# A change to a kernel

A Trainium2 kernel in raw Bass. Each change is traced through the code before it is run; then its result is given, and at the end why.

## The inputs

From the reference program:

~~~python
D_MODEL = 1024
BATCH = 1
SEQ = 1024
DEPTH = 1
DEC_BATCH = 8
DEC_SEQ = 1
PAST_LEN = 1024
PAGE_SIZE = 128
HEAD_DIM = 64
H_A = 8
KV_A = 2
G_A = H_A // KV_A
H_B = 8
WINDOW_A = 128
DILATIONS = ((128, 1), (512, 4), (2048, 16))
WINDOW_B = 2048
BLOCK = 128
BAND = 128
ROT_DIM = HEAD_DIM // 4
ROPE_THETA = 500000.0
Q_A = H_A * HEAD_DIM
K_A = KV_A * HEAD_DIM
Q_B = H_B * HEAD_DIM
D_MIX = Q_A + Q_B
D_IN = Q_A + 2 * K_A + 3 * Q_B
SPLITS = (Q_A, Q_A + K_A, Q_A + 2 * K_A, Q_A + 2 * K_A + Q_B, Q_A + 2 * K_A + 2 * Q_B)
PEER_HEADS = 8
PEER_QDIM = 256
N_KEYS = 128
N_EXPERTS = N_KEYS * N_KEYS
PEER_TOPK = 16
PEER_CHUNK = 128
EPS = 1e-6
kernel_name = 'hymba_swa_sink_dilated_peer_step'
_drawn_inputs = setup_inputs
def setup_inputs(seed: int = 0) -> dict:
    key = jax.random.key(seed)
    ks = jax.random.split(key, 17)
    nrm = lambda k, shape, scale: scale * jax.random.normal(k, shape, jnp.float32)
    w_a_buf = min(WINDOW_A, PAST_LEN)
    w_b_buf = min(WINDOW_B, PAST_LEN)
    return {
        'x_prompt': nrm(ks[0], (BATCH, SEQ, D_MODEL), 1.0),
        'x_sample': nrm(ks[1], (DEC_BATCH, DEC_SEQ, D_MODEL), 1.0),
        'cache_swa_kv': nrm(ks[2], (DEPTH, DEC_BATCH, w_a_buf, 2, KV_A, HEAD_DIM), 1.0),
        'cache_dil_kv': nrm(ks[3], (DEPTH, DEC_BATCH, w_b_buf, 2, H_B, HEAD_DIM), 1.0),
        'attn_norm': 1.0 + nrm(ks[4], (DEPTH, D_MODEL), 0.02),
        'w_in': nrm(ks[5], (DEPTH, D_MODEL, D_IN), D_MODEL ** -0.5),
        'sinks': nrm(ks[6], (DEPTH, H_A), 0.5),
        'out_norm_a': 1.0 + nrm(ks[7], (DEPTH, Q_A), 0.02),
        'out_norm_b': 1.0 + nrm(ks[8], (DEPTH, Q_B), 0.02),
        'w_out': nrm(ks[9], (DEPTH, D_MIX, D_MODEL), D_MIX ** -0.5),
        'ffn_norm': 1.0 + nrm(ks[10], (DEPTH, D_MODEL), 0.02),
        'peer_w_q': nrm(ks[11], (DEPTH, D_MODEL, PEER_HEADS * PEER_QDIM), D_MODEL ** -0.5),
        'peer_sub_keys': nrm(ks[12], (DEPTH, PEER_HEADS, 2, N_KEYS, PEER_QDIM // 2), (PEER_QDIM // 2) ** -0.5),
        'peer_u': nrm(ks[13], (DEPTH, N_EXPERTS, D_MODEL), D_MODEL ** -0.5),
        'peer_v': nrm(ks[14], (DEPTH, N_EXPERTS, D_MODEL), PEER_HEADS ** -0.5),
        'final_norm': 1.0 + nrm(ks[15], (D_MODEL,), 0.02),
    }
def setup_inputs(seed=0):
    import zlib
    import numpy as np
    out = dict(_drawn_inputs(seed))
    spreads = {}
    factors = {'sinks': 6.324,
     'out_norm_a': 10.429,
     'out_norm_b': 10.375,
     'ffn_norm': 10.481,
     'final_norm': 8.112}
    for name, (base, spread) in spreads.items():
        noise = np.random.default_rng([zlib.crc32(name.encode()), seed]).standard_normal(out[name].shape)
        drawn = base * np.exp(spread * noise) if base else spread * noise
        out[name] = jnp.asarray(drawn.astype(out[name].dtype))
    for name, factor in factors.items():
        out[name] = (out[name] * factor).astype(out[name].dtype)
    return out
~~~

## The kernel

This version passes the check below. Parts that the changes do not touch are left out, as marked.

~~~python
from contextlib import ExitStack
import concourse.bass as bass
from concourse import mybir
F32 = mybir.dt.float32
U32 = mybir.dt.uint32
I32 = mybir.dt.int32
ALU = mybir.AluOpType
ACT = mybir.ActivationFunctionType
AX_X = mybir.AxisListType.X
P = 128
D = 1024
NT = 8
NS = 8
KD = D // P
# ... lines 15 to 27 left out
IN_GROUPS = ((0,), (1, 2), (3, 4), (5, 6), (7, SAMPLE))
GROUPS = IN_GROUPS
ORDER = tuple(t for g in GROUPS for t in g)
OI = {t: i for i, t in enumerate(ORDER)}
# ... lines 32 to 35 left out
PLACE_IN_GROUP = {t: s for g in GROUPS for s, t in enumerate(g)}
GROUP_OF = {t: g for g, group in enumerate(GROUPS) for t in group}
IN_OF = {t: g for g, group in enumerate(IN_GROUPS) for t in group}
# ... lines 39 to 49 left out
W_AT = {x: (b, i) for b in range(2) for i, x in enumerate(W_LOADS[b])}
def rows_of(t):
    return NS if t == SAMPLE else P
def bands_of(group):
    prompt = tuple(t for t in group if t != SAMPLE)
    out = [(0, prompt)]
    if SAMPLE in group:
        out.append((len(prompt), (SAMPLE,)))
    return out
def projection_stages(g):
    items = [(c, t) for c in CHUNKS for t in IN_GROUPS[g]]
    out = []
    for i in range(len(items) + 3):
        if i < len(items):
            c, t = items[i]
            if c == "kva":
                out.append(("xg", t, 0, 0, 0.0, 1.3))
            out.append(("z", c, t, 0, 7.0 if c != "kva" else 3.8, 0.0))
        if 1 <= i <= len(items):
            c, t = items[i - 1]
            out.append(("ze", c, t, 0 if i < len(items) else 2, 0.0, 0.0 if c == "vb" else 1.6))
        if 3 <= i and items[i - 3][0] != "vb" and items[i - 3][1] != SAMPLE:
            out.append(("zv", *items[i - 3], 0, 0.0, 0.0))
        if 2 <= i <= len(items) + 1 and items[i - 2][0] != "vb" and items[i - 2][1] != SAMPLE:
            out.append(("zt", *items[i - 2], 0 if i < len(items) else 1, 1.7, 0.0))
    return out
def attention_stages(t):
    blocks = t + 1
    out = []
    if t == 0:
        for a in range(HEADS + 1):
            if a < HEADS:
                out += [("s", t, a, 0, 0.8, 0.0), ("sm", t, a, 0, 0.0, 2.0), ("se", t, a, 0, 0.0, 0.0)]
# ... lines 83 to 85 left out
    else:
        for a in range(HEADS):
            out += [("s", t, a, 0, 0.5 + 0.22 * blocks, 0.0), ("sm", t, a, 1, 0.0, 1.2 + 0.14 * blocks),
# ... lines 89 to 92 left out
def norm_stages(t):
    return [("n1", t, 0, 0, 0.0, 0.0), ("n2", t, 0, 1, 0.0, 3.0), ("n3", t, 0, 1, 0.0, 0.0),
            ("nt", t, 0, 1, 3.2, 0.0), ("ng", t, 0, 1, 0.0, 0.0)]
# ... lines 96 to 104 left out
def output_stages(g):
    first = [[("o", t, 0, 0, 7.0, 0.0), ("o", t, 1, 0, 7.0, 0.0)] for t in GROUPS[g]]
    out = list(first[0])
    for i, t in enumerate(GROUPS[g]):
        after = first[i + 1] if i + 1 < len(first) else [None, None]
        out += [("ox", t, 0, 2, 0.0, 1.3), after[0], ("os", t, 0, 1, 0.0, 0.0), ("on", t, 0, 1, 0.0, 3.0), after[1],
                ("oh", t, 0, 0, 0.0, 1.4), ("ht", t, 0, 1, 3.2, 0.0), ("hv", t, 0, 1, 0.0, 0.0)]
    return [s for s in out if s]
def ranking_stages(g):
# ... lines 114 to 122 left out
    def ranks(h):
        out = []
        for s, tiles in bands_of(group):
            for t in tiles:
                out += [("r0", g, h, 0, 0.0, 3.3, t), ("r1", g, h, 0, 0.0, 2.2, t)]
            out += [("r2", g, h, 0, 0.0, 1.9, tiles), ("r3", g, h, 0, 0.0, 2.0, tiles)]
        return out + [("ge", g, h, 0, 0.0, 0.0), ("gd", g, h, 1, 0.0, 0.9)]
    out = scores(0)
    for h in range(HEADS):
        one, other = ranks(h), scores(h + 1) if h + 1 < HEADS else []
        while one or other:
            if len(one) >= len(other):
                out.append(one.pop(0))
            else:
                out.append(other.pop(0))
    return out
PHASES = (
# ... lines 140 to 163 left out
def section_of(p):
    last = pick_u(p - 1) if p else None
    if last is None:
        return None
    if last[0] == "s":
        return ("s", 0) if last[1] == NS - 1 else None
    return ("f", last[1] // TOPK) if last[1] % TOPK == TOPK - 1 else None
# ... lines 171 to 179 left out
def times_of(s):
    kind, a, b = s[:3]
    sample = SAMPLE in (a, b) if kind in ("ze", "z") else a == SAMPLE
    n = a + 1 if kind in ("s", "sm", "se", "p", "pe", "v") else 0
    first = n == 1
    group = GROUPS[a] if kind in ("q", "qe", "k", "ke", "ge", "gd") else ()
    if kind == "z":
        return (("PE", 3.8 if a == "kva" else 7.2),)
    if kind == "ze":
        return (("ACT", 0.7),) + ((("DVE", 1.7),) if a != "vb" else ())
    if kind == "o":
        return (("PE", 7.2),)
    if kind == "r0":
        return (("DVE", 3.4),)
    return {
        "xg": (("DVE", 1.4 if a else 3.0),), "zt": (("PE", 0.5 if a == "kva" else 1.8),),
        "zv": (("ACT", 0.35 if a == "kva" else 0.65),),
        "s": (("PE", 0.8 if first else 0.6 + 0.25 * n),), "sm": (("DVE", 1.9 if first else 1.3 + 0.14 * n),),
        "se": (("ACT", 1.4 if first else 1.3 + 0.12 * n),), "p": (("PE", 0.9 if first else 0.8 + 0.4 * n),),
        "pe": (("ACT", 0.5 if first else 0.9 + 0.12 * n),), "v": (("PE", 0.7 if first else 0.7 + 0.3 * n),),
        "vd": (("DVE", 0.6),), "vo": (("ACT", 0.6),),
        "n1": (("ACT", 1.5),), "n2": (("DVE", 2.9),), "n3": (("ACT", 1.3),), "nt": (("PE", 3.3),), "ng": (("ACT", 2.4),),
        "ox": (("DVE", 1.35),), "os": (("ACT", 1.3),), "on": (("DVE", 2.9),), "oh": (("DVE", 1.4),),
        "ht": (("PE", 3.3),), "hv": (("ACT", 1.3),),
        "q": (("PE", 3.4 if len(group) == 1 else 4.0),), "qe": (("ACT", 0.36),), "k": (("PE", 0.45 * len(group)),),
        "ke": (("ACT", 0.4),), "r1": (("DVE", 2.4),), "r2": (("DVE", 2.0),), "r3": (("DVE", 2.1),),
        "ge": (("ACT", 0.3),), "gd": (("DVE", 0.9),),
        "sin": (("DVE", 2.2),), "smul": (("DVE", 2.7 if b == 0 else 1.6),), "ssc": (("PE", 1.6),),
        "ssm": (("DVE", 2.6),), "sse": (("ACT", 1.2),), "ssd": (("DVE", 1.5),), "spr": (("PE", 1.5),),
        "spe": (("ACT", 1.0),), "spv": (("PE", 2.4),), "sod": (("DVE", 2.0),), "sfo": (("PE", 1.8),),
        "so": (("DVE", 1.3),), "sx": (("DVE", 0.3), ("PE", 0.6)), "sy": (("DVE", 0.4),),
    }[kind]
def merged(queues):
    queues = [list(q) for q in queues]
    def work(q):
        return sum(time for s in q for _, time in times_of(s))
    total = [work(q) for q in queues]
    out = []
    while any(queues):
        i = max((i for i, q in enumerate(queues) if q), key=lambda i: work(queues[i]) / total[i])
        out.append(queues[i].pop(0))
    return out
BASE = [s for phase in PHASES for s in merged(phase)]
AT = {s[:3] + tuple(s[6:7]): n for n, s in enumerate(BASE)}
def inputs_of(n):
    s = BASE[n]
    kind, a, b = s[:3]
    def at(*key):
        return [AT[key]] if key in AT else []
    def last(*kinds):
        return [m for m in range(n) if BASE[m][0] in kinds][-1:]
    def items(k, back):
        before = [m for m in range(n) if BASE[m][0] == k]
        return before[-back:-back + 1] if back > 1 else before[-1:]
    two = 2 if kind in ("s", "sm", "p", "pe", "v", "vd") and a == 0 else 1
    if kind == "z":
        return at("xg", b, 0) + last("ze") + last("sm") + last("ox")
    if kind == "ze":
        return at("z", a, b) + last("zt") + (last("s") if b > 1 else [])
    if kind == "zt":
        return at("ze", a, b) + items("zv", 2) + last("pe") + last("hv") + last("ng")
    if kind == "zv":
        return at("zt", a, b) + (last("s") if b > 1 else [])
    if kind == "s":
        return (last("zv") + last("ze") if b == 0 else []) + items("sm", two) + items("vo", two) + last("ox")
    if kind == "sm":
        return at("s", a, b) + items("p", two) + (last("z") + last("nt") + last("ht") if b == 0 else [])
    if kind == "se":
        return at("sm", a, b)
    if kind == "p":
        return at("se", a, b) + items("pe", two) + (last("zv") + last("hv") + last("ng") if b == 0 else [])
    if kind == "pe":
        return at("p", a, b) + items("v", two) + (last("z") if b == 0 else [])
    if kind == "v":
        return at("pe", a, b) + items("vo", two)
    if kind == "vd":
        return at("se", a, b) + items("vo", two)
    if kind == "vo":
        return at("v", a, b) + at("vd", a, b)
    if kind == "q":
        return last("hv") + last("ke") + last("vo")
    if kind == "qe":
        return at("q", a, b) + last("k")
    if kind == "k":
        return at("qe", a, b)
    if kind == "ke":
        return at("k", a, b) + [m for m in range(n) if BASE[m][0] == "r0"][-len(GROUPS[a]) - 1:-len(GROUPS[a])]
    if kind == "r0":
        return at("ke", a, 2 * b + 1)
    if kind == "ge":
        return last("r1")
    if kind == "gd":
# ... lines 272 to 278 stand in the diff
        "sfo": last("sod"), "so": last("sfo"), "sx": last("gd") + last("ke"), "sy": last("sx"),
    }.get(kind, [])
def weights_of(n):
    s = BASE[n]
    if s[0] == "z" and s[2] == IN_GROUPS[IN_OF[s[2]]][0]:
        chunk = ("in", IN_OF[s[2]], s[1])
    elif s[0] == "o" and s[1] == GROUPS[GROUP_OF[s[1]]][0]:
        chunk = ("out", GROUP_OF[s[1]], s[2])
    elif s[0] == "q" and s[2] % 4 == 0:
        chunk = ("q", s[1], s[2] // 4)
    else:
        return None
    b, i = W_AT[chunk]
# ... lines 292 to 300 left out
HOP = 0.15
PACE = 2.9
class Planner:
    def __init__(self):
# ... lines 305 to 307 left out
        self.parts = {e: [(n, i, time) for n, s in enumerate(BASE) for i, (on, time) in enumerate(times_of(s)) if on == e]
                      for e in ENGINES}
        self.inputs = [inputs_of(n) for n in range(len(BASE))]
        self.weights = [weights_of(n) for n in range(len(BASE))]
        self.frees = set(self.weights)
        self.base = dict.fromkeys(ENGINES, 0)
        self.part_end, self.begins = {}, {}
        self.given = {}
        for n, s in enumerate(BASE):
            if s[0] == "r3":
# ... lines 318 to 328 left out
        for k in "uv":
            line = [g for g in self.gathers if g[0] == k]
            self.nth.update({g: line[i - (RU if k == "u" else RV)] if i >= (RU if k == "u" else RV) else None
                             for i, g in enumerate(line)})
        self.others = []
        self.deadlines()
    def transfers_of(self, n):
        s = BASE[n]
        if s[0] == "ht":
# ... lines 338 to 347 left out
    def deadlines(self):
        self.by = []
        cost = [sum(time for on, time in times_of(s) if on != "ACT") for s in BASE]
        marks = [(self.given[0, 0], 0)]
        for t in ORDER[1:]:
            p = [p for p in range(PLACES) if pick_u(p) is not None and tile_of(pick_u(p)) == t][0]
            n = self.given[t, 0]
            if n > marks[-1][0]:
                marks.append((n, max(p - 10, 1)))
# ... lines 357 to 359 left out
        while i + 1 < len(marks):
            j = max(range(i + 1, len(marks)), key=lambda j: (total[j] - total[i]) / (marks[j][1] - marks[i][1]))
            done = 0.0
            for n in range(marks[i][0] + 1, marks[j][0] + 1):
                done += cost[n]
                self.by.append(marks[i][1] + (marks[j][1] - marks[i][1]) * done / (total[j] - total[i]))
            i = j
        self.by += [PLACES] * (len(BASE) - len(self.by))
        for n, p in marks[1:]:
            reach = {n: 0.0}
            for m in range(n, -1, -1):
                if m in reach:
                    own = sum(time + HOP for _, time in times_of(BASE[m]))
                    for k in self.inputs[m]:
                        reach[k] = max(reach.get(k, 0.0), reach[m] + own)
# ... lines 375 to 395 left out
    def ready_stage(self, e):
        if self.base[e] == len(self.parts[e]):
            return None
        n, i, _ = self.parts[e][self.base[e]]
        if i:
            return self.part_end[n, i - 1] + HOP if (n, i - 1) in self.part_end else None
        ready = 0.0
        for m in self.inputs[n]:
            key = (m, len(times_of(BASE[m])) - 1)
            if key not in self.part_end:
                return None
            ready = max(ready, self.part_end[key] + HOP)
        m = self.weights[n]
        if m is not None:
# ... lines 410 to 415 stand in the diff
        return ("s", 0) if pick[0] == "s" else ("f", pick[1] // TOPK)
    def ready_pick(self, e):
        while self.pick[e] < len(self.picks[e]):
            kind, p, _ = self.picks[e][self.pick[e]]
            if kind == "dot":
                return self.landed.get(("u", p))
            if kind == "arg":
                need = ("gd", ("g", p[1] // HEADS, p[1] % HEADS)) if p[0] == "f" else None
                if need:
                    n = self.given[need[1]]
                    return self.part_end.get((n, 0))
                return 0.0
            if kind == "tanh":
                return self.ends.get(("arg", p))
            if kind == "gate":
                return self.ends.get(("tanh", p))
            if kind == "fsum":
                last = max((q for q in self.on_pe if self.on_pe[q] and OI[tile_of(pick_v(q))] <= OI[p]), default=None)
                return 0.0 if last is None else self.ends.get(("weigh", last))
            if kind == "fsq":
                return self.ends.get(("fsum", p))
            if kind == "fscale":
                return self.ends.get(("fsq", p))
            if kind == "frows":
                return 0.0
            gate = self.ends.get(("gate", self.section_at(p)))
# ... lines 442 to 462 left out
    def load(self, e, p):
        out = 0.0
        for kind, q, time in self.picks[e][self.pick[e]:self.pick[e] + 40]:
# ... lines 466 to 468 left out
            if kind == "weigh" and self.on_pe.get(q) != (e == "PE"):
# ... lines 470 to 475 left out
    def send(self):
# ... lines 477 to 479 left out
        ready = self.pool
        if k == "u":
# ... lines 482 to 484 left out
            key = (n, len(times_of(BASE[n])) - 1)
            if key not in self.part_end:
                return False
            ready = max(ready, self.part_end[key] + HOP)
        older = self.nth[g]
        if older is not None:
            done = self.ends.get(("dot" if k == "u" else "weigh", older[1]))
            if done is None:
                return False
            ready = max(ready, done + HOP)
        self.pool = ready + 1.15
        if k == "u" and p % 40 == 20 and p < 160:
            self.others.append((ready, 11.0))
        for job in sorted(j for j in self.others if j[0] <= ready):
            self.dma = max(self.dma, job[0]) + job[1]
            self.others.remove(job)
        self.dma = max(self.dma, ready + 1.3) + 1.42
        self.landed[g] = self.dma + 1.6
        self.sent += 1
        if k == "v":
            at = self.landed[g]
            pe, dve = max(self.free["PE"], at - 6.0) + self.load("PE", p), max(self.free["DVE"], at - 6.0) + self.load("DVE", p)
            self.on_pe[p] = pick_v(p)[0] == "s" or pe + 0.6 <= dve
        return True
    def plan(self):
        while True:
# ... lines 511 to 513 left out
            for e in ENGINES:
                stage, pick = self.ready_stage(e), self.ready_pick(e)
                now = self.free[e]
                if stage is None and pick is None:
                    continue
                first = None
                if stage is not None:
                    n = self.parts[e][self.base[e]][0]
                    first = (max(now, stage), 0 if self.by[n] <= self.place() else 2, "stage")
                if pick is not None:
                    at = max(now, pick)
                    other = (at, 1, "pick")
# ... lines 526 to 530 left out
            (at, _, what), e = best
            if what == "stage":
                n, i, time = self.parts[e][self.base[e]]
                self.base[e] += 1
                self.begins.setdefault(n, at)
                self.part_end[n, i] = self.free[e] = at + time
                if i + 1 == len(times_of(BASE[n])):
                    us = self.transfers_of(n) + (5.6 if n in self.frees else 0.0)
                    if us:
                        self.others.append((at + time + 0.5, us))
                self.order[e].append(("stage", n))
            else:
                kind, p, time = self.picks[e][self.pick[e]]
                self.pick[e] += 1
                self.ends[kind, p] = at + time + HOP
                self.free[e] = at + time
                self.order[e].append((kind, p))
        assert self.sent == len(self.gathers) and all(self.base[e] == len(self.parts[e]) for e in ENGINES)
        assert all(self.pick[e] == len(self.picks[e]) for e in ENGINES) or True
        return self.on_pe
    def place(self):
        for kind, p, _ in self.picks["DVE"][self.pick["DVE"]:]:
            if kind in ("dot", "weigh"):
                return p
        return PLACES
    def engine_order(self, e):
        out, n = [], 0
        for kind, x in self.order[e]:
            if kind == "stage":
                out += [("stage", BASE[m]) for m in range(n, x + 1)]
                n = x + 1
            else:
# ... lines 563 to 572 stand in the diff
            at.append((latest, 1, p, ("place", p)))
# ... lines 574 to 582 stand in the diff
ZT = {x: i for i, x in enumerate(x for x in Z_ITEMS if x[0] != "vb" and x[1] != SAMPLE)}
# ... lines 584 to 590 stand in the diff
X_LOADS = (("sq", 0), ("sq", 1), ("sq", 2), ("o", 0), ("sq", 3), ("sq", 4), ("o", 1), ("o", 2), ("sq", 5), ("sq", 6),
           ("o", 3), ("o", 4), ("sq", 7), ("sq", SAMPLE), ("o", 5), ("o", 6), ("o", 7), ("o", SAMPLE))
XL = {x: i for i, x in enumerate(X_LOADS)}
U_ENTRY, U_FREE = {}, []
V_ENTRY, V_FREE = {}, []
_dots = _pe = _dve = 0
for _p in range(PLACES):
    if pick_u(_p) is not None:
        _dots += 1
        U_ENTRY[_p] = len(U_FREE)
        U_FREE += [_dots] * (2 if pick_u(_p)[0] == "s" else 1)
    if pick_v(_p) is not None:
        V_ENTRY[_p] = len(V_FREE)
        if ON_PE[_p]:
            _pe += 1
            V_FREE.append(("pe", _pe))
        else:
            _dve += 1
            V_FREE.append(("dve", _dve))
PE_PLACES = [p for p in range(PLACES) if ON_PE.get(p)]
PE_ORD = {p: i for i, p in enumerate(PE_PLACES)}
# ... lines 612 to 615 left out
def pe_through(t):
    upto = [p for p in PE_PLACES if OI[tile_of(pick_v(p))] <= OI[t]]
    return len(upto), sum(tile_of(pick_v(p)) == t for p in upto)
DIAGS = [p for p in PE_PLACES if pick_v(p)[0] == "f"]
DIAG_ORD = {p: i for i, p in enumerate(DIAGS)}
def build(nc, x_all, xT_all, cache_swa, cache_dil, w_in, sinks, w_out, w_q, keys, peer_u, peer_v, ident, gain_cols,
          ffn_gain, final_gain, rope_cs, mask_b, mask_a, mask_sb, mask_sa, iota16, eye8, eye_tok, head_mask, h_rows,
          y_p, y_s, swa_p, dil_p, swa_s, dil_s):
    with ExitStack() as ctx:
# ... lines 625 to 633 left out
        def scratch(name, shape):
            return nc.dram_tensor(name, shape, F32, kind="Internal").ap()
        qT_scr = scratch("qT_scr", (NT, P, KD * P))
        x2_scr = scratch("x2_scr", (NT * P + NS, D))
        h_scr = scratch("h_scr", (NT * P + NS, D))
        zS_scr = scratch("zS_scr", (NS, D_IN))
        KTB = sb("KTB", [P, 4, D])
        VB = sb("VB", [P, NT, 512])
        kTA = sb("kTA", [P, D])
        vA = sb("vA", [P, NT, P])
        u_ring = sb("u_ring", [P, RU, D])
        v_ring = sb("v_ring", [P, RV, D])
# ... lines 646 to 648 left out
        S = sb("S", [P, D + 256])
        PT = sb("PT", [P, 10, P])
        o_all = sb("o_all", [P, D])
        xbuf = sb("xbuf", [P, D])
        accs = sb("accs", [P, 2, D])
        hb = sb("hb", [P, 2, D])
        maskB = sb("maskB", [P, D])
        maskA = sb("maskA", [P, 256])
        hgain = sb("hgain", [P, D])
        fgain = sb("fgain", [P, D])
# ... lines 659 to 718 left out
        xT_flat = {t: T[:, IN_OF[t] % 2, IN_GROUPS[IN_OF[t]].index(t) * D:(IN_GROUPS[IN_OF[t]].index(t) + 1) * D]
# ... lines 720 to 722 left out
        hT = [T[:, g % 2, 0:KD * width_of(group)].rearrange("p (k n) -> p k n", k=KD)
              for g, group in enumerate(GROUPS)]
        def columns(t):
            return slice(P * PLACE_IN_GROUP[t], P * PLACE_IN_GROUP[t] + rows_of(t))
# ... lines 727 to 733 left out
        s_newq = xbuf[0:8, :].rearrange("p (s n) -> p s n", s=2)
        s_mB, s_mA = xbuf[0:64, 0:264], xbuf[0:64, 264:400]
        s_hm = xbuf[0:64, 512:1024]
# ... lines 737 to 746 left out
        acc = pb("acc", [P, D])
        pS = pb("pS", [P, D])
        pT = pb("pT", [P, D])
# ... lines 750 to 760 left out
        x2_out = [sem(f"x2_out{t}") for t in range(NT + 1)]
        h_out = [sem(f"h_out{t}") for t in range(NT + 1)]
# ... lines 763 to 843 left out
        def _(sp):
            def load_weights(b, i):
                kind, g, part = W_LOADS[b][i]
                if i:
# ... lines 848 to 850 left out
                    elif was == "out":
                        sp.wait_ge(o_mm, 2 * (OI[GROUPS[wg][-1]] + 1))
# ... lines 853 to 864 left out
            for b in range(2):
                for i in range(len(W_LOADS[b]) - 1):
                    kind, g, part = W_LOADS[b][i]
                    if W_LOADS[b][i + 1] == ("out", 4, 0):
                        at = ("sfo", 0, 0)
                    elif kind == "in":
                        at = ("z", part, IN_GROUPS[g][-1])
                    elif kind == "out":
                        at = ("o", GROUPS[g][-1], 1)
                    else:
                        at = ("q", g, 4 * part + 3)
                    next_load.setdefault(at, []).append((b, i + 1))
            def load_xT(t):
                sp.dma_start(xT_flat[t], xT_all[:, D * t:D * t + KD * rows_of(t)]).then_inc(xT_in[t], 16)
            def load_x(kind, t):
                i = XL[kind, t]
                if i:
                    was, wt = X_LOADS[i - 1]
                    if was == "sq":
                        sp.wait_ge(x_sq, IN_ORDER.index(wt) + 1)
                    else:
                        sp.wait_ge(o_h, OI[wt] + 1)
                        sp.wait_ge(x2_out[wt], 16)
                R = rows_of(t)
                sp.dma_start(xbuf[0:R, :], x_all[t * P:t * P + R, :]).then_inc(x_in, 16)
            def cache_copy(r):
                n = 1023 * D
                src = cache_dil[r:r + 1].rearrange("r s n -> r (s n)")[:, D:D + n]
# ... lines 893 to 895 left out
            def store_z(c, t):
                rows = slice(t * P, (t + 1) * P)
# ... lines 898 to 906 left out
                elif c == "kb":
                    slot = ZBUF[c, t] % 2
                    sp.wait_ge(z_rope, ROPED[c, t] + 1)
                    sp.dma_start(dil_p[rows, 0:512], zbuf[slot]).then_inc(zb_out[slot], 16)
                elif c == "vb":
                    sp.wait_ge(z_ev, ZI[c, t] + 1)
                    sp.dma_start(dil_p[rows, 512:1024], VB[:, t, :]).then_inc(row_out, 16)
# ... lines 914 to 925 left out
                g = IN_OF[t]
                n = sum(IN_OF[s[1]] <= g for s in STAGED)
                sp.wait_ge(q_out[0], 16 * ((n + 1) // 2))
                sp.wait_ge(q_out[1], 16 * (n // 2))
                sp.wait_ge(zt_mm, ZT_UPTO[g])
                wait_zbuf(g)
                sp.wait_ge(a_s, 8 * IN_GROUPS[g][0])
                sp.dma_start(qT[:, t % 2, :, :].rearrange("p b n -> p (b n)"), qT_scr[t]).then_inc(q_in[t % 2], 16)
            def stores_of(slot, x):
                return sum(ZBUF[y] % 2 == slot and (y[1] == SAMPLE or y[0] == "kb" or y == ("kva", NT - 1))
                           for y in Z_ITEMS[:ZI[x] + 1] if y in ZBUF)
            def wait_zbuf(g):
# ... lines 938 to 950 stand in the diff
                    sp.wait_ge(f_sq, t - 1)
                sp.dma_start(hb[:, t % 2, :], h_scr[t * P:(t + 1) * P, :]).then_inc(hb_in[t % 2], 16)
            def load_acc(t):
                i, R = OI[t], rows_of(t)
                sp.wait_ge(x2_out[t], 16)
                need(sp, y_out[i % 2], 16 * (i // 2))
                sp.dma_start(accs[0:R, i % 2, :], x2_scr[t * P:t * P + R, :]).then_inc(ac_in[i % 2], 16)
            def store_y(t):
                i = OI[t]
                sp.wait_ge(f_y, i + 1)
                if t == SAMPLE:
                    sp.dma_start(y_s, accs[0:NS, i % 2, :]).then_inc(y_out[i % 2], 16)
# ... lines 963 to 968 left out
            def sample_in():
# ... lines 970 to 977 left out
                sp.wait_ge(x2_out[6], 16)
# ... lines 979 to 1008 left out
            load_x("sq", 0)
            load_weights(1, 0)
            sp.dma_start(rcs[:, :, :], rope_cs).then_inc(c_in, 16)
            for dst, src in ((maskB[:, :], mask_b), (maskA[:, :], mask_a), (sink[:, :], sinks.broadcast_to([P, HEADS])),
                             (hgain[:, :], ffn_gain.broadcast_to([P, D])), (iota[:, :], iota16),
                             (e8[:, :, :], eye8), (tok8[:, :], eye_tok), (hrow[:, :], h_rows), (fgain[:, :], final_gain.broadcast_to([P, D]))):
                sp.dma_start(dst, src).then_inc(c2_in, 16)
            for r in range(NS):
                sp.dma_start(s_sink[r * 8:r * 8 + 8, :], sinks.rearrange("a h -> h a")).then_inc(c2_in, 16)
            load_xT(1)
            load_xT(2)
            load_xT(SAMPLE)
# ... lines 1021 to 1027 stand in the diff
                    if s[0] == "ze":
                        store_z(s[1], s[2])
                        if s[1:3] == ("kb", 0):
                            load_x("sq", 1)
                        if s[1:3] == ("qb", 0):
                            load_x("sq", 2)
                        if s[1:3] == ("kva", 0):
                            sp.dma_start(keysT[:, :, :], keys).then_inc(keys_in, 16)
                    elif s[0] == "zv":
                        if s[1:3] in STAGED:
                            store_q(s[1], s[2])
                        if s[1] == "qb" and s[2] in (2, 4, 6, 7):
                            if s[2] < 7:
                                load_q(s[2] - 1)
                            load_q(s[2])
                    elif s[0] == "s" and s[1] == 0 and s[2] % 2 == 0:
                        if s[2] == 4:
                            load_x("o", 0)
                        cache_copy(copies.pop(0))
# ... lines 1047 to 1059 stand in the diff
                        load_x("o", s[1])
                    elif s[0] == "n1" and s[1] == SAMPLE:
                        sp.wait_ge(s_out, 1)
                        load_x("o", 7)
                    elif s[0] == "sin":
                        sample_in()
                        sample_keys(0)
                        sample_masks()
                    elif s[0] == "smul" and s[2] == 1:
                        if s[1] + 1 < NS:
                            sample_keys(s[1] + 1)
                        else:
                            sample_values(0)
# ... lines 1073 to 1094 left out
            for i in range(2):
                sp.wait_ge(y_out[i], 16 * len(ORDER[i::2]))
                sp.wait_ge(zb_out[i], 16 * stores_of(i, Z_ITEMS[-1]))
        @block.gpsimd
        def _(pool):
# ... lines 1100 to 1108 left out
            def fetch_u(entry, table, rows):
                ring_slot_free(U_FREE, entry, RU)
                pool.indirect_dma_start(u_ring[:, entry % RU, :], None, table, bass.IndirectOffsetOnAxis(rows, 0))\
                    .then_inc(u_in[entry % RU], 16)
            def fetch_v(entry, rows):
                ring_slot_free(V_FREE, entry, RV)
                pool.indirect_dma_start(v_ring[:, entry % RV, :], None, peer_v, bass.IndirectOffsetOnAxis(rows, 0))\
# ... lines 1116 to 1121 left out
            for p in range(PLACES):
                u, v = pick_u(p), pick_v(p)
                if u is not None:
                    if u == ("s", 0):
                        pool.wait_ge(sx_idx, 1)
                        pool.wait_ge(h_out[SAMPLE], 16)
# ... lines 1128 to 1131 left out
                    if u[0] == "s":
                        fetch_u(U_ENTRY[p] + 1, h_scr, hrow[:, u[1]:u[1] + 1])
# ... lines 1134 to 1136 left out
        def _(pe):
            seen = {"ze": 0, "zv": 0, "ox": 0, "hv": 0, "ng": 0, "ke": 0, "sm": 0, "pe": 0}
            def z(c, t):
                i, g = ZI[c, t], IN_OF[t]
                b, j = W_AT["in", g, c]
                w, R = COLS[c][1], rows_of(t)
                if t == IN_GROUPS[g][0]:
                    pe.wait_ge(wt_in[b], 16 * (j + 1))
                    if c == CHUNKS[0]:
                        need(pe, o_x2, seen["ox"])
                        need(pe, a_max, seen["sm"])
# ... lines 1148 to 1154 left out
            def z_transposes(c, t):
# ... lines 1156 to 1162 left out
                need(pe, n_T, seen["ng"])
# ... lines 1164 to 1168 left out
            def scores(t, a):
                A, p, par = 8 * t + a, a // 2, a % 2
                rows = slice(64 * par, 64 * par + 64)
                if a == 0:
# ... lines 1173 to 1178 left out
                    need(pe, o_x2, seen["ox"])
                if t == 0:
                    need(pe, a_max, A - 1)
                    base = 512 * par
                    pe.matmul(pS[:, base:base + P], qT[rows, 0, 4 + p, :], KTB[rows, p, 0:P], start=True, stop=True)
                    pe.matmul(pS[:, base + 256:base + 384], qT[rows, 0, p, :], kTA[rows, 0:P],
# ... lines 1185 to 1189 left out
                for b0, b1 in halves_of(blocks_of(t)):
                    pe.matmul(pS[:, b0 * P:b1 * P], qT[rows, q, 4 + p, :], KTB[rows, p, b0 * P:b1 * P],
                              start=True, stop=True)
                pe.matmul(pM[:, 0:256], qT[rows, q, p, :], kTA[rows, (t - 1) * P:(t + 1) * P],
                          start=True, stop=True).then_inc(a_s, 1)
            def prob_transposes(t, a):
                A, par = 8 * t + a, a % 2
                pe.wait_ge(a_exp, A + 1)
                if a == 0:
                    need(pe, zt_ev, seen["zv"])
                    need(pe, h_T, seen["hv"])
                    need(pe, n_T, seen["ng"])
                if t == 0:
                    need(pe, a_te, A - 1)
                    pe.transpose(pT[:, 512 * par:512 * par + P], S[:, 640 * par:640 * par + P], idn[:, :])
                    pe.transpose(pT[:, 512 * par + P:512 * par + 2 * P], S[:, 640 * par + 256:640 * par + 384],
# ... lines 1206 to 1208 left out
                for k in range(blocks_of(t)):
                    pe.transpose(pT[:, k * P:(k + 1) * P], S[:, k * P:(k + 1) * P], idn[:, :])
                for k in range(2):
                    m = pe.transpose(pM[:, 256 + k * P:256 + (k + 1) * P], S[:, D + k * P:D + (k + 1) * P], idn[:, :])
                m.then_inc(a_t, 1)
            def values(t, a):
                A, p, par = 8 * t + a, a // 2, a % 2
                cols = slice(p * P + par * HD, p * P + par * HD + HD)
# ... lines 1217 to 1230 left out
            def norm_transposes(t):
                R = rows_of(t)
                pe.wait_ge(n_s, OI[t] + 1)
                need(pe, a_te, seen["pe"])
                for k in range(KD):
                    m = pe.transpose(pT[:, k * P:k * P + R], S[0:R, k * P:(k + 1) * P], idn[0:R, 0:R])
                m.then_inc(n_t, 1)
            def out_projection(t, half):
                g, R = GROUP_OF[t], rows_of(t)
                b, j = W_AT["out", g, half]
                pe.wait_ge(wt_in[b], 16 * (j + 1))
                pe.wait_ge(n_T, OI[t] + 1)
                need(pe, o_x2, OI[t])
                need(pe, a_max, seen["sm"])
# ... lines 1245 to 1248 left out
            def h_transposes(t):
                R = rows_of(t)
                pe.wait_ge(o_h, OI[t] + 1)
                need(pe, n_T, seen["ng"])
                need(pe, h_T, OI[t])
                for k in range(KD):
                    m = pe.transpose(pT[:, k * P:k * P + R], S[0:R, k * P:(k + 1) * P], idn[0:R, 0:R])
# ... lines 1256 to 1269 left out
            def key_scores(g, i):
# ... lines 1271 to 1274 left out
                for t in GROUPS[g]:
                    s, R = PLACE_IN_GROUP[t], rows_of(t)
# ... lines 1277 to 1283 left out
            def sample_scores():
                pe.wait_ge(s_mul, NS)
                need(pe, a_max, seen["sm"])
# ... lines 1287 to 1291 left out
            def sample_probs():
                pe.wait_ge(s_prob, 1)
                need(pe, n_T, seen["ng"])
# ... lines 1295 to 1300 left out
            def sample_pv(r):
                c = slice(64 * r, 64 * r + 64)
                last = r == NS - 1
# ... lines 1304 to 1309 left out
                pe.matmul(pS[0:64, 0:512], s_pT[:, 1, c], s_v[:, 1, :], start=False, stop=last)
                pe.matmul(pS[0:64, 512:640], s_pT[:, 2, c], s_vA, start=False, stop=last).then_inc(s_pv, 1)
# ... lines 1312 to 1318 left out
            def weigh(p):
# ... lines 1320 to 1322 left out
                first, last = PE_ORD[p] == upto - own, PE_ORD[p] == upto - 1
                if first:
                    need(pe, f_acc, OI[t])
# ... lines 1326 to 1332 left out
                for half in range(2):
                    m = pe.matmul(acc[0:R, half * 512:(half + 1) * 512], w,
                                  v_ring[:, entry % RV, half * 512:(half + 1) * 512],
                                  start=first, stop=last, skip_group_check=True)
                m.then_inc(v_pe, 1)
            for what, s in PLAN_OF["PE"]:
                if what == "weigh":
# ... lines 1340 to 1352 left out
                elif kind == "nt":
# ... lines 1354 to 1356 left out
                elif kind == "ht":
# ... lines 1358 to 1375 left out
        def _(act):
            seen = {"z": 0, "nt": 0, "s": 0, "v": 0, "p": 0, "r1": 0}
            def copy(out, in_, scale=1.0):
                return act.activation(out, in_, ACT.Copy, scale=scale)
            def square(t):
                i, R = IN_ORDER.index(t), rows_of(t)
# ... lines 1382 to 1384 left out
                act.activation(xbuf[0:R, :], xbuf[0:R, :], ACT.Square, accum_out=ss[0:R, t:t + 1]).then_inc(x_sq, 1)
            def z_out(c, t):
                i, R, w = ZI[c, t], rows_of(t), COLS[c][1]
# ... lines 1388 to 1410 left out
            def z_transposed(c, t):
# ... lines 1412 to 1414 left out
                cols = slice(t * P, (t + 1) * P)
# ... lines 1416 to 1429 left out
            def softmax(t, a):
# ... lines 1431 to 1434 left out
                B = S[:, 640 * par:640 * par + P] if t == 0 else S[:, 0:n]
                Aw = S[:, 640 * par + 256:640 * par + 384] if t == 0 else S[:, D:D + 256]
# ... lines 1437 to 1462 left out
            def norm(t):
                R = rows_of(t)
# ... lines 1465 to 1468 left out
                for half in range(2):
                    c = slice(512 * half, 512 * half + 512)
                    m = act.activation(S[0:R, c], o_all[0:R, c], ACT.Square, accum_out=ssn[0:R, half:half + 1])
                m.then_inc(n_sq, 1)
            def norm_scale(t):
                R = rows_of(t)
                act.wait_ge(n_sq, OI[t] + 1)
                act.wait_ge(n_rs, OI[t] + 1)
                for half in range(2):
                    c = slice(512 * half, 512 * half + 512)
                    m = copy(S[0:R, c], o_all[0:R, c], rsn[0:R, half:half + 1])
                m.then_inc(n_s, 1)
            def norm_gain(t):
                g, R = GROUP_OF[t], rows_of(t)
                act.wait_ge(n_t, OI[t] + 1)
# ... lines 1484 to 1486 left out
            def out_squares(t):
                R = rows_of(t)
                act.wait_ge(o_x2, OI[t] + 1)
                need(act, n_t, seen["nt"])
                if OI[t]:
                    act.wait_ge(h_t, OI[t])
                    act.wait_ge(h_out[ORDER[OI[t] - 1]], 16)
                act.activation(S[0:R, 0:D], xbuf[0:R, :], ACT.Square, accum_out=ssh[0:R, 0:1]).then_inc(o_sq, 1)
            def h_transposed(t):
                g, R = GROUP_OF[t], rows_of(t)
                act.wait_ge(h_t, OI[t] + 1)
# ... lines 1498 to 1517 left out
            def gate_exp(g, h):
                act.wait_ge(r_sub, seen["r1"])
                for s, tiles in bands_of(GROUPS[g]):
                    R = rows_of(tiles[0])
                    c = slice(s, s + len(tiles))
# ... lines 1523 to 1548 left out
            def final_squares(t):
                i, R = OI[t], rows_of(t)
# ... lines 1551 to 1554 left out
            for what, s in PLAN_OF["ACT"]:
                if what != "stage":
                    {"tanh": tanh, "diag": spread, "fsq": final_squares}[what](s)
# ... lines 1558 to 1577 left out
                elif kind == "ng":
                    norm_gain(s[1])
                elif kind == "os":
# ... lines 1581 to 1598 left out
        def _(dve):
            D_ = dve.drain
            seen = {"z": 0, "oh": 0, "ht": 0, "nt": 0, "v": 0}
            def rsqrt(out, total, count, R, c):
                r, c = slice(0, R), slice(0, c)
# ... lines 1604 to 1620 left out
            def x_gain(t):
                i, g, R = IN_ORDER.index(t), IN_OF[t], rows_of(t)
                if t == IN_GROUPS[g][0]:
                    n = len(IN_GROUPS[g])
                    dve.wait_ge(x_sq, i + n)
                    cols = slice(t, t + n)
                    rsqrt(rs[:, cols], ss[:, cols], D, P, n).then_inc(x_rs, 1)
# ... lines 1628 to 1632 left out
            def rope(c, t):
                if c == "vb":
                    return
                R = rows_of(t)
# ... lines 1637 to 1651 left out
            def maxima(t, a):
# ... lines 1653 to 1657 left out
                if a == 0:
                    need(dve, z_mm, seen["z"])
                    need(dve, n_t, seen["nt"])
                    need(dve, h_t, seen["ht"])
                    if seen["ht"]:
                        dve.wait_ge(h_out[ORDER[seen["ht"] - 1]], 16)
                D_()
                if t == 0:
                    need(dve, a_t, A - 1)
                    base = 640 * par
                    dve.tensor_tensor_reduce(S[:, base:base + P], pS[:, 512 * par:512 * par + P], maskB[:, 7 * P:],
                                             0.125, NEG, ALU.add, ALU.max, amax[:, b, 0:1])
                    dve.tensor_tensor_reduce(S[:, base + 256:base + 384], pS[:, 512 * par + 256:512 * par + 384],
                                             maskA[:, P:], 0.125, NEG, ALU.add, ALU.max, amax[:, b, 1:2])
                else:
                    need(dve, a_t, A)
                    n = blocks_of(t) * P
                    dve.tensor_tensor_reduce(S[:, 0:n], pS[:, 0:n], maskB[:, D - n:], 0.125, NEG, ALU.add, ALU.max,
                                             amax[:, b, 0:1])
                    dve.tensor_tensor_reduce(S[:, D:D + 256], pM[:, 0:256], maskA[:, :], 0.125, NEG,
# ... lines 1678 to 1691 left out
            def norm(t):
                R = rows_of(t)
                dve.wait_ge(n_sq, OI[t] + 1)
                rsqrt(rsn[0:R, :], ssn[0:R, :], 512, R, 2).then_inc(n_rs, 1)
            def residual(t):
                R = rows_of(t)
                dve.wait_ge(x_in, 16 * (XL["o", t] + 1))
                dve.wait_ge(o_mm, 2 * (OI[t] + 1))
                dve.tensor_tensor(xbuf[0:R, :], xbuf[0:R, :], pS[0:R, :], ALU.add).then_inc(o_x2, 1)
            def h_scale(t):
                R = rows_of(t)
                dve.wait_ge(o_sq, OI[t] + 1)
                rsqrt(rsh[0:R, :], ssh[0:R, :], D, R, 1)
            def h_rows(t):
                R = rows_of(t)
                D_()
                dve.scalar_tensor_tensor(S[0:R, 0:D], xbuf[0:R, :], rsh[0:R, 0:1], hgain[0:R, :], ALU.mult,
# ... lines 1709 to 1728 left out
            def rank_halves(g, h, t):
                R, u, s = rows_of(t), unit_of(t), PLACE_IN_GROUP[t]
# ... lines 1731 to 1736 left out
            def rank_sums(g, h, t):
                R, u, s = rows_of(t), unit_of(t), PLACE_IN_GROUP[t]
# ... lines 1739 to 1758 left out
            def places_of(tiles):
                n, R = len(tiles), rows_of(tiles[0])
# ... lines 1761 to 1772 left out
            def numbers(g, h, tiles):
                n, R, s0 = len(tiles), rows_of(tiles[0]), SLOT[tiles[0]]
# ... lines 1775 to 1778 left out
            def gate(g, h):
                dve.wait_ge(r_exp, seen_g[0] + 1)
                for s, tiles in bands_of(GROUPS[g]):
                    n, R, s0 = len(tiles), rows_of(tiles[0]), SLOT[tiles[0]]
                    c = slice(s, s + n)
# ... lines 1784 to 1798 left out
            def dot_heads(out, k, q, n, rows, groups):
                prod = s_prod[0:rows, 0:n]
# ... lines 1801 to 1829 left out
            R64 = slice(0, 64)
# ... lines 1831 to 1903 left out
            def weigh(p):
                v, e = pick_v(p), V_ENTRY[p]
                t, section, j = v[1] // P, v[1] // TOPK, v[1] % TOPK
                i = OI[t]
# ... lines 1908 to 1912 left out
            def final_sum(t):
                i, R = OI[t], rows_of(t)
# ... lines 1915 to 1919 left out
            def final_scale(t):
                i, R = OI[t], rows_of(t)
                dve.wait_ge(f_sq, i + 1)
                rsqrt(rsf[0:R, :], ssf[0:R, :], D, R, 1)
            def final_rows(t):
                i, R = OI[t], rows_of(t)
# ... lines 1926 to 1931 left out
            for what, s in PLAN_OF["DVE"]:
                if what != "stage":
                    of_picks[what](s)
# ... lines 1935 to 1940 left out
                elif kind == "sm":
# ... lines 1942 to 1946 left out
                elif kind == "ox":
# ... lines 1948 to 1980 left out
def tables(np):
# ... lines 1982 to 1993 left out
    rows = np.concatenate([np.arange(896, 1024), np.arange(512, 896, 4), np.arange(0, 512, 16)])
# ... lines 1995 to 2013 left out
def kernel(x_prompt, x_sample, cache_swa_kv, cache_dil_kv, attn_norm, w_in, sinks, out_norm_a, out_norm_b,
# ... lines 2015 to 2043 left out
    for name in _INS:
        a = np.ascontiguousarray(arrays[name])
        feeds[f"in_{name}"] = a
        args.append(nc.dram_tensor(f"in_{name}", a.shape, mybir.dt.from_np(a.dtype), kind="ExternalInput").ap())
    for name, shape in _OUTS:
        args.append(nc.dram_tensor(f"out_{name}", shape, F32, kind="ExternalOutput").ap())
# ... lines 2050 to 2055 left out
~~~

## The check

Each version is built for the chip and then run in the instruction-level simulator with its race detector on. The run must end, and the outputs must be finite and agree with the reference within bounds. A version can fail by a data race, a semaphore race, a deadlock, NaN or inf, wrong values, a read of memory that it has not written, or a refusal by the build. The simulator fills memory that was never written with NaN and refuses most reads of bytes that still belong to an earlier tile. The race detector takes semaphore waits and drains, with what follows from them, as order. Queue order serves between TensorE's matmuls and transposes, except in the row-tile case below; on another engine it does not order a compute instruction's write after an earlier compute instruction's read, whatever the distance. It also counts as data races, when nothing orders them, two engines on one PSUM bank and 32-partition quadrant, reads included; two matmuls from different row tiles of one tiling mode into one bank and quadrant; and two Pool instructions in which different Q7 cores both read or both write the same 16 partitions, the cores being counted from each operand's start partition. A wait on an engine's compute instruction covers its earlier compute instructions. Most reads of SBUF or PSUM bytes last written under another tensor's name are refused, padding included.

## Change 1, to the kernel above

~~~diff
--- before.py
+++ after.py
@@ -272,7 +272,7 @@
         return at("ge", a, b)
     return {
         "n1": last("vo") + last("so") + last("p"), "n2": last("n1"), "n3": last("n2"), "nt": last("n3") + last("pe"),
-        "ng": last("nt"), "o": last("ng") + last("ox") + last("sm"), "ox": last("o"), "os": last("ox") + last("ht") + last("nt"),
+        "ng": last("nt"), "o": last("ng") + last("ox") + last("sm"), "ox": last("o") + last("oh"), "os": last("ox") + last("ht") + last("nt"),
         "on": last("os"), "oh": last("on"), "ht": last("oh") + last("ng") + last("hv"), "hv": last("ht"),
         "sin": last("v") + last("oh") + last("n3"), "ssc": last("smul") + last("sm"), "ssm": last("ssc"), "sse": last("ssm"),
         "ssd": last("sse"), "spr": last("ssd") + last("ng"), "spe": last("spr"), "spv": last("spe"), "sod": last("spv"),
@@ -410,6 +410,8 @@
             if (m, 0) not in self.part_end:
                 return None
             ready = max(ready, self.part_end[m, 0] + 9.0)
+        if BASE[n][0] == "ox" and self.inputs[n][-1] > 0 and BASE[self.inputs[n][-1]][0] == "oh":
+            ready = max(ready, self.part_end[self.inputs[n][-1], 0] + 7.0)
         return ready
     def section_at(self, p):
         pick = pick_v(p)
@@ -563,10 +565,7 @@
                 out.append((kind, x))
         return out + [("stage", s) for s in BASE[n:]]
     def in_time(self):
-        at, latest = [], 0.0
-        for n, s in enumerate(BASE):
-            latest = max(latest, self.begins.get(n, latest))
-            at.append((latest, 0, n, ("stage", s)))
+        at = [(self.part_end[n, len(times_of(s)) - 1], 0, n, ("stage", s)) for n, s in enumerate(BASE)]
         latest = 0.0
         for p in range(PLACES):
             latest = max(latest, self.ends.get(("dot", p), self.ends.get(("weigh", p), latest)))
@@ -574,9 +573,9 @@
         return [x[3] for x in sorted(at, key=lambda x: x[:3])]
 _planner = Planner()
 ON_PE = _planner.plan()
-PLAN = _planner.in_time()
+PLAN_SP = _planner.in_time()
 PLAN_OF = {e: _planner.engine_order(e) for e in ENGINES}
-Z_ITEMS = [s[1:3] for w, s in PLAN if w == "stage" and s[0] == "z"]
+Z_ITEMS = [s[1:3] for s in BASE if s[0] == "z"]
 ZI = {x: i for i, x in enumerate(Z_ITEMS)}
 ZBUF = {x: i for i, x in enumerate(x for x in Z_ITEMS if x[0] != "vb" or x[1] == SAMPLE)}
 ROPED = {x: i for i, x in enumerate(x for x in Z_ITEMS if x[0] != "vb")}
@@ -584,7 +583,7 @@
 STAGED = {x: i for i, x in enumerate(x for x in Z_ITEMS if x[0] in ("qa", "qb") and 0 < x[1] < NT)}
 SLOTS = 5
 SLOT = {t: i % SLOTS for t, i in OI.items()}
-R3 = [s for w, s in PLAN if w == "stage" and s[0] == "r3"]
+R3 = [s for s in BASE if s[0] == "r3"]
 RANKED = {(t, s[2]): i + 1 for i, s in enumerate(R3) for t in s[6]}
 def width_of(group):
     return sum(rows_of(t) for t in group)
@@ -938,13 +937,12 @@
                 last = Z_ITEMS[Z_UPTO[g] - 1]
                 for slot in range(2):
                     need(sp, zb_out[slot], 16 * stores_of(slot, last))
-            def store_rows(t):
-                R = rows_of(t)
-                rows = slice(t * P, t * P + R)
+            def store_x2(t):
                 sp.wait_ge(o_x2, OI[t] + 1)
-                sp.dma_start(x2_scr[rows, :], xbuf[0:R, :]).then_inc(x2_out[t], 16)
+                sp.dma_start(x2_scr[t * P:t * P + rows_of(t), :], xbuf[0:rows_of(t), :]).then_inc(x2_out[t], 16)
+            def store_h(t):
                 sp.wait_ge(o_h, OI[t] + 1)
-                sp.dma_start(h_scr[rows, :], S[0:R, 0:D]).then_inc(h_out[t], 16)
+                sp.dma_start(h_scr[t * P:t * P + rows_of(t), :], S[0:rows_of(t), 0:D]).then_inc(h_out[t], 16)
             def load_hb(t):
                 sp.wait_ge(h_out[t], 16)
                 if t >= 2:
@@ -1021,7 +1019,7 @@
             copies = list(range(NS))
             waiting = []
             ended = set()
-            for what, s in PLAN:
+            for what, s in PLAN_SP:
                 if what == "stage":
                     for b, i in next_load.get(s[:3], ()):
                         load_weights(b, i)
@@ -1047,13 +1045,16 @@
                         if s[2] == 6:
                             sp.dma_start(swa_s[:, 0:127 * 256].rearrange("r (a b) -> r a b", a=16),
                                          cache_swa[:, 256:].rearrange("r (a b) -> r a b", a=16)).then_inc(cache_out, 16)
+                    elif s[0] == "ox":
+                        store_x2(s[1])
+                    elif s[0] == "oh":
+                        store_h(s[1])
+                        if s[1] in (1, 3, 5, 7):
+                            load_x("o", ORDER[OI[s[1]] + 1])
                     elif s[0] == "ht":
                         t = s[1]
-                        store_rows(t)
                         waiting += [("hb", t)] if t != SAMPLE else []
                         waiting.append(("acc", t))
-                        if t in (1, 3, 5, 7):
-                            load_x("o", ORDER[OI[t] + 1])
                     elif s[0] == "q" and s[1:3] in SQUARES:
                         load_x("sq", SQUARES[s[1:3]])
                     elif s[0] == "n1" and s[1] in (1, 3, 5):
~~~

### Trace

1. The hunks, in order.
 - `inputs_of`: "ox" gains `last("oh")`. Planner only.
 - `ready_stage`: an "ox" whose last input is an "oh" becomes ready 7.0 after it. Planner only, but engine orders and `ON_PE` may move.
 - `in_time`: stages are keyed by the end of their last part instead of the running maximum of begins.
 - `PLAN` becomes `PLAN_SP`; `Z_ITEMS` and `R3` now come from `BASE`.
 - `store_rows` splits into `store_x2` (o_x2, x2_out, xbuf, x2_scr) and `store_h` (o_h, h_out, S, h_scr).
 - The SP loop: `store_x2` at "ox"; `store_h` and the next `load_x("o", ...)` at "oh"; "ht" keeps only the `waiting` entries.

2. Does "ox" indexing break? For the first tile, `last("oh")` is `[]`, so `self.inputs[n][-1]` is the index of an "o" and the test on "oh" is false. For later tiles the inputs are [o, oh] and `part_end[oh, 0]` exists, because the loop above returned None otherwise. The "oh" of the previous tile precedes in `BASE`, as `output_stages` emits each tile's "oh" before the next "ox". No cycle arises.

3. Does `in_time` find every key? `part_end[n, len(times_of(s)) - 1]` is set for each part, and `plan` asserts every `base[e] == len(parts[e])`. Every listed kind has at least one time. The sort key `(time, 0, n)` against `(latest, 1, p)` stays comparable.

4. Do the counters change? The old key was a running maximum with ties by n, so the old stage order was `BASE` order. `Z_ITEMS` and `R3` from `BASE` are therefore the same lists, and `ZI`, `ZBUF`, `ROPED`, `STAGED` and `RANKED` keep their numbers. This matters because the new SP order may differ from `BASE`.

5. SP now follows planned completion. An item placed by a stage's end T waits on instructions that the model says ended by T, so their modelled inputs are ahead of it on SP. The question is which real dependencies lie outside the model. Z-stores first: `z` has input `last("ze")`, and z_i stands before ze_{i-1}, so z_i follows ze_{i-2}. Thus ze_{i-2} ends before ze_i. Adjacent ze's swap only when the later one ends on ACT, which is c == "vb". For a prompt tile that store uses only `row_out`; (vb, SAMPLE) is two items after the preceding chunk's last. The zb_out slot order holds.

6. `load_q(t)` at ("zv", "qb", t) waits q_out for all staged items of the group. All zv's are ACT stages, and ACT takes stages in `BASE` order, so `store_q` calls keep their order ahead of it.

7. `load_q` also calls `wait_zbuf(g)`, which needs stores counted by `stores_of(slot, last)`. In group 4 a SAMPLE store counts. If (qb, SAMPLE) is within `Z_UPTO[4]`, can zv(qb,7) end before ze(qb,SAMPLE)? With z(qb,SAMPLE) ending at T and nothing interleaved: ze takes ACT to about T+0.85 and DVE to T+2.7; zt(qb,7) takes PE to T+1.8 and zv ACT to T+2.6. That would be a swap by 0.1, and SP would then wait for a store queued behind it. However, `merged` mixes the projection with other queues by remaining work, so PE stages can stand between ze and zt, and ACT stages between zt and zv. `CHUNKS`, `Z_UPTO` and `PHASES` are left out, so this stays open as a possible deadlock, not a shown one.

8. `store_x2` and `store_h` for tile t. The "oh" follows "on", "os" and "ox" in the inputs, so ox ends first and `store_x2(t)` precedes `store_h(t)` on SP. Each waits for its own producer: `sp.wait_ge(o_x2, OI[t] + 1)`, `sp.wait_ge(o_h, OI[t] + 1)`. Both transfers name the same rows as before.

9. Is xbuf overwritten under a read? `load_x` after an "o" load waits `o_h` for `OI[wt] + 1` and `x2_out[wt]` for 16. The first covers the DVE read in `h_rows`, and by `o_sq` the ACT square; the second covers the store. Issuing it at "oh" instead of "ht" removes neither wait, and h transposes read S, not xbuf.

10. Is S overwritten under `store_h`? `out_squares` waits `h_t` and `h_out` of the preceding tile; `maxima` with a == 0 waits `h_out[ORDER[seen["ht"] - 1]]`. The Trainium skill says that a DMA's full 16 means all its data has landed, and the store keeps its full count of 16. Moving the store earlier on SP keeps those waits satisfiable.

11. The order of x loads: `X_LOADS` demands o0, sq3, sq4, o1, o2 and so on. The "o" loads hang on n1(1), oh(1), n1(3), oh(3), n1(5), oh(5), n1(SAMPLE), oh(7). oh(1) follows n1(1) through n2, n3, nt, ng, o and ox, so these keep order; o2 waits for o_h of tile 1 and x2_out[1], both enqueued by then. The sq loads hang on "q" stages of PE; their modelled ends against n1 depend on `SQUARES` and `PHASES`, which are left out.

12. The sample part puts data in xbuf. `sin` has `last("oh")` as input, so it sorts after the preceding oh and its `store_h`; `sample_in` waits `x2_out[6]`, whose store now sits at ox(6). SP has waited `o_h` in `store_h(6)` before it. n1(SAMPLE) still waits `s_out` before o7, then oh(7) issues the SAMPLE load. `sample_keys(r+1)` at smul(r,1) precedes smul(r+1,0) on DVE.

13. `waiting` gets hb and acc at ht. `load_hb` waits `h_out[t]`, `load_acc` waits `x2_out[t]`; both stores sort before ht, which has oh as input. Most weight loads come at the end of their last user, matching `part_end[m, 0] + 9.0` in the planner.

14. Weighing: no data wait is dropped, and no operand or allocation is new. The riskiest new thing is the completion-ordered SP queue, above all `load_q(7)` against the store of ze(qb,SAMPLE); a cycle there would be a deadlock. The moved accesses to xbuf and S are closed by `sp.wait_ge(x2_out[wt], 16)` and the `h_out` waits. The forecast is a pass, with deadlock as the chief alternative.

Verdict before the run: it passes the check (chance of passing: 66 in 100).

### Result

The version passed the check. It also gave the right result on a Trainium2 chip.

## Why change 1 passed

A near version deadlocked:

~~~text
DeadlockException: Deadlock detected!
simulate(): machine quiescent with 5 timeline(s) still parked — deadlock:
  Core 0: DVE waits for SP, SP waits for DVE.
  Core 0: DVE is stuck at I-21045 (EventSemaphore, just before kernel.py:1699): x_in (Sem114) is 112 and must be >= 128. SP I-189 (DMACopy, kernel.py:886) would add 16, but comes 2 instructions after I-186, where SP is stuck; 10 more instructions would add to it.
  Core 0: SP is stuck at I-186 (DMACopy, kernel.py:940): o_x2 (Sem181) is 2 and must be >= 3. DVE I-21046 (TensorTensor, kernel.py:1699) would add 1, but comes 1 instruction after I-21045, where DVE is stuck; 6 more instructions would add to it.
[cut]
~~~

From that version to this one:

~~~diff
--- before.py
+++ after.py
@@ -273,5 +273,5 @@
     return {
         "n1": last("vo") + last("so") + last("p"), "n2": last("n1"), "n3": last("n2"), "nt": last("n3") + last("pe"),
-        "ng": last("nt"), "o": last("ng") + last("ox") + last("sm"), "ox": last("o"), "os": last("ox") + last("ht") + last("nt"),
+        "ng": last("nt"), "o": last("ng") + last("ox") + last("sm"), "ox": last("o") + last("oh"), "os": last("ox") + last("ht") + last("nt"),
         "on": last("os"), "oh": last("on"), "ht": last("oh") + last("ng") + last("hv"), "hv": last("ht"),
         "sin": last("v") + last("oh") + last("n3"), "ssc": last("smul") + last("sm"), "ssm": last("ssc"), "sse": last("ssm"),
@@ -411,4 +411,6 @@
                 return None
             ready = max(ready, self.part_end[m, 0] + 9.0)
+        if BASE[n][0] == "ox" and self.inputs[n][-1] > 0 and BASE[self.inputs[n][-1]][0] == "oh":
+            ready = max(ready, self.part_end[self.inputs[n][-1], 0] + 7.0)
         return ready
     def section_at(self, p):
@@ -1048,10 +1050,10 @@
                     elif s[0] == "oh":
                         store_h(s[1])
+                        if s[1] in (1, 3, 5, 7):
+                            load_x("o", ORDER[OI[s[1]] + 1])
                     elif s[0] == "ht":
                         t = s[1]
                         waiting += [("hb", t)] if t != SAMPLE else []
                         waiting.append(("acc", t))
-                        if t in (1, 3, 5, 7):
-                            load_x("o", ORDER[OI[t] + 1])
                     elif s[0] == "q" and s[1:3] in SQUARES:
                         load_x("sq", SQUARES[s[1:3]])
~~~

An SP queue in planned completion order could most easily break where a store waits for a result that needs a load queued behind it. `residual(t)` waits `x_in` for `16 * (XL["o", t] + 1)`. `store_x2(t)` waits `o_x2` for `OI[t] + 1`.

The near version's message fits tile 2. `("o", 2)` is entry 7 of `X_LOADS`, so 16 × 8 = 128. SP stood at an `o_x2` wait for 3, which is `store_x2(2)`. The load for tile 2 hung on ht(1), and SP I-189, behind the stuck I-186, would have added the 16.

After oh(1) ends at T, ox(2) on DVE can end at T+1.35 by the planner. ht(1) on PE ends no sooner than 0.15 + 3.3 = T+3.45. So ox(2) could sort first.

Now `load_x("o", ORDER[OI[s[1]] + 1])` is issued at oh. DVE takes its stages in `BASE` order, so oh(1) ends before ox(2) and the load precedes `store_x2(2)`. `"ox": last("o") + last("oh")` makes that order explicit, and the 7.0 likely models the load's time. Whether the move alone suffices was not run.

The rule, from the code and the message: a queue that blocks must issue a load before any wait that needs it.

The trace in hindsight. The forecast was right, but the deciding pair was not traced. Step 9 checks only that moving the load "removes neither wait". Step 11 orders the x loads among themselves. Neither sets `load_x("o", 2)` against `store_x2(2)`, the cycle in the near run. Step 2 reads the new ox input only for index errors and for a cycle among planner inputs.

Step 14 ranks "above all `load_q(7)`" as the riskiest order; the near run deadlocked at the x load instead. Step 7's 2.7 and 2.6 recount correctly, but `projection_stages` itself puts the next `z` before zt(qb,7) unless qb is the last chunk. `CHUNKS` is left out, and the pass settles that doubt for this plan. Step 11 also leaned on left-out `SQUARES` and `PHASES`, and step 12 on `PHASES`. Step 11 is wrong that the sq loads hang on "q" stages without exception: `load_x("sq", 0)` stands before the loop, and those of tiles 1 and 2 hang on ze(kb,0) and ze(qb,0). Its list of "o" loads also omits `load_x("o", 0)`, which hangs on s(0,4).

To carry over. When a DMA queue is reordered by planned completion times, check for each load that it is issued before any wait on that queue whose producer needs the load; compare the planned ends of the two stages they hang on.
